# A change to a kernel

A Trainium2 kernel in raw Bass. Each change is traced through the code before it is run; then its result is given, and at the end why.

## The inputs

From the reference program:

~~~python
D_MODEL = 1024
BATCH = 1
SEQ = 256
DEPTH = 1
D_A = D_MODEL
K_A = 3
D_B = D_MODEL
K_B = 31
N_MEM = 256
N_HEADS = 4
HEAD_DIM = D_MODEL // N_HEADS
D_ATT = N_HEADS * HEAD_DIM
N_BRANCH = 3
D_FF = 2816
K_F = 3
EPS = 1e-6
IN_SPLITS = (3 * D_A, 3 * D_A + 2 * D_B, 3 * D_A + 2 * D_B + D_ATT)
D_IN = 3 * D_A + 2 * D_B + D_ATT + N_BRANCH * D_MODEL
DEPTH_2 = 2
GRID_W = 64
HEAD_DIM_2 = 64
Q_BLOCK = 128
ROPE_THETA = 10000.0
A_HEADS = 8
A_KV_HEADS = 2
B_HEADS = 8
B_Q_RANK = 384
B_KV_RANK = 256
B_NOPE = 64
B_ROPE = 32
B_V = 64
C_HEADS = 16
C_WIN_ROWS = 8
C_WIN_COLS = 16
D_FF_2 = 4 * D_MODEL
A_Q = A_HEADS * HEAD_DIM_2
A_KV = A_KV_HEADS * HEAD_DIM_2
EVEN_SPLITS = (A_Q, A_Q + A_KV, A_Q + 2 * A_KV, A_Q + 2 * A_KV + B_Q_RANK,
               A_Q + 2 * A_KV + B_Q_RANK + B_KV_RANK)
EVEN_IN = A_Q + 2 * A_KV + B_Q_RANK + B_KV_RANK + B_ROPE
MIX_WIDTH = A_HEADS * HEAD_DIM_2 + B_HEADS * B_V
C_WIDTH = C_HEADS * HEAD_DIM_2
N_EVEN = (DEPTH_2 + 1) // 2
def setup_inputs(seed=0):
    out = dict(first_inputs(seed))
    for name, value in second_inputs(seed + 1).items():
        if name != "x":
            out[name + "_2"] = value
    return out
def setup_inputs(seed=0):
    import zlib
    import numpy as np
    out = dict(_drawn_inputs(seed))
    spreads = {}
    factors = {'norm_mem_g': 8.0,
     'b_gate': 8.0,
     'conv_b_bias': 3.004,
     'ln_b_g': 6.469,
     'ln_b_b': 6.22,
     'norm_ffn_g': 3.825,
     'norm_mix_2': 3.0,
     'ev_a_q_norm_2': 8.0,
     'ev_a_k_norm_2': 8.0,
     'ev_b_q_norm_2': 8.0,
     'ev_b_kv_norm_2': 8.0,
     'od_rpb_2': 5.035}
    for name, (base, spread) in spreads.items():
        noise = np.random.default_rng([zlib.crc32(name.encode()), seed]).standard_normal(out[name].shape)
        drawn = base * np.exp(spread * noise) if base else spread * noise
        out[name] = __import__('jax').numpy.asarray(drawn.astype(out[name].dtype))
    for name, factor in factors.items():
        out[name] = (out[name] * factor).astype(out[name].dtype)
    return out
~~~

## The kernel

This version passes the check below. Parts that the changes do not touch are left out, as marked.

~~~python
from contextlib import ExitStack
import concourse.bass as bass
from concourse import mybir
F32 = mybir.dt.float32
F32R = mybir.dt.float32r
ACT = mybir.ActivationFunctionType
ALU = mybir.AluOpType
AX = mybir.AxisListType
P = 128
S = 256
T = S // P
D = 1024
KD = D // P
EPS = 1e-6
R = 3
# ... lines 16 to 22 stand in the diff
D_FF2 = 4096
FP = D_FF2 // 256
MEM_HEADS, MEM_HD = 4, 256
A_HEADS, A_KV, B_HEADS, HD = 8, 2, 8, 64
B_NOPE, B_ROPE = 64, 32
# ... lines 28 to 30 left out
Z_K, Z_V, Z_CQ, Z_CKV, Z_KR = 512, 640, 768, 1152, 1408
C_HEADS = 16
GRID_W = 64
RPB_H, RPB_W = 15, 31
# ... lines 35 to 41 stand in the diff
G_F2A = G_EVO + 4
G_QK = G_F2A + 2 * FP
G_V, G_ODO = G_QK + 8, G_QK + 12
G_F2B = G_ODO + 4
G_END = G_F2B + 2 * FP
LOW4 = {0: 1, 1: 1, 2: 1, 3: 1}
# ... lines 48 to 55 stand in the diff
    ("ev_tr", {0: 3, 1: 3, 2: 3, 3: 2}), ("att2", HEADS16), ("ev_out", LOW4),
    ("n_ffn2a", LOW4), ("ffn2a", HIGH4), ("n_mix2b", LOW4),
    ("qk", {0: 2, 1: 2, 2: 2, 3: 2}), ("v", HIGH4), ("att3", HEADS16), ("od_out", LOW4),
    ("n_ffn2b", LOW4), ("ffn2b", HIGH4),
]
def earlier_bank_uses():
    count, uses = [0] * 8, {}
    for name, used in PHASES:
        uses[name] = list(count)
        for bank, n in used.items():
# ... lines 66 to 74 stand in the diff
            return ctx.enter_context(nc.sbuf_tensor(name, shape, dt))
        def sem(name):
            return ctx.enter_context(nc.semaphore(name))
        raw = sb("raw", [P, R, SLOT])
        whi = sb("whi", [P, R, SLOT], F32R)
        wlo = sb("wlo", [P, R, SLOT], F32R)
        p_hi = sb("p_hi", [P, KD * S], F32R)
        p_lo = sb("p_lo", [P, KD * S], F32R)
        q_hi = sb("q_hi", [P, KD * S], F32R)
        q_lo = sb("q_lo", [P, KD * S], F32R)
        x = sb("x", [P, T, D])
        xn = sb("xn", [P, T, D])
        kreg = sb("kreg", [P, 2048])
# ... lines 88 to 91 left out
        UP = K_B - 1 + S
# ... lines 93 to 95 left out
        cwf = sb("cwf", [P, K_F * FT])
        ident = sb("ident", [P, P])
        mean_w = sb("mean_w", [P, P])
        stat = sb("stat", [P, 260])
        ps = ctx.enter_context(nc.psum_tensor("ps", [P, 8, BW], F32))
# ... lines 101 to 111 left out
        def bank(b, a=0, z=BW):
            return ps[:, b, a:z]
        mem_rows = merged[:, :].rearrange("p (t n) -> p t n", t=T)
        vec_rows = gates[0:NV, 0:D]
        cwf_rows = gates[0:FT, D:D + K_F * P]
        uglu = misc[:, 0:KD * UP].rearrange("p (c n) -> p c n", c=KD)
        conv = misc[:, KD * UP:KD * UP + KD * S]
        v_tok = vreg[:, :].rearrange("p (t n) -> p t n", t=T)
# ... lines 120 to 140 left out
        lo_ready = sem("lo_ready")
        slot_used = sem("slot_used")
        bank_read = [sem(f"bank_read{b}") for b in range(8)]
        mem_in, x_in, vec_in, cwf_in = sem("mem_in"), [sem(f"x_in{t}") for t in range(T)], sem("vec_in"), sem("cwf_in")
        gain_in, rope_in, rpb_in = sem("gain_in"), sem("rope_in"), sem("rpb_in")
        const_ready = sem("const_ready")
        vec_tr = sem("vec_tr")
        norm_sq, norm_ms, norm_r = sem("norm_sq"), sem("norm_ms"), sem("norm_r")
        norm_xn, norm_tr, norm_hi = sem("norm_xn"), sem("norm_tr"), sem("norm_hi")
        glu, conv_tap, pool_tap = sem("glu"), sem("conv_tap"), sem("pool_tap")
# ... lines 151 to 169 left out
        def heads_mem():
            units = [dict(q=(qreg[:, BW * h:BW * h + BW], P, BW), k=(kreg[:, BW * h:BW * h + BW], P, BW),
                          v=v_tok[:, :, h * MEM_HD:(h + 1) * MEM_HD], rows=(slice(0, P),),
                          chunks=(((0, 0), (S, S)),)) for h in range(MEM_HEADS)]
            return units
        def heads_even():
# ... lines 176 to 180 left out
            units += [dict(q=(kreg[0:B_QK, BW * c:BW * c + BW], B_QK, BW), k=(vreg[0:B_QK, BW * c:BW * c + BW], B_QK, BW),
# ... lines 182 to 184 left out
        def heads_odd():
            both = (slice(0, HD), slice(HD, P))
            return [dict(q=(qreg[:, S * c:S * c + S], P, S), k=(kreg[:, S * c:S * c + S], P, S),
                         v=v_tok[:, :, P * c:P * c + P].rearrange("p t (h n) -> p t h n", h=2), rows=both,
# ... lines 189 to 197 left out
        def unit_parts(u, unit, H):
# ... lines 199 to 202 left out
            def v_place(part):
                if H == 1:
                    return part[:, UNIT_V:UNIT_V + T * S].rearrange("p (t n) -> p t n", t=T)
                return part[:, UNIT_V:UNIT_V + T * 256].rearrange("p (t h n) -> p t h n", t=T, h=4)[:, :, 0:3:2, 0:HD]
            return qk, (unit["v"], v_place(hi_part), v_place(lo_part))
# ... lines 208 to 215 stand in the diff
                    sp.wait_ge(lo_ready, g - R + 1 + R * i)
                sp.dma_start(raw[:, g % R, 0:kk * n].rearrange("p (k n) -> p k n", k=kk),
                             src).then_inc(raw_in[g % R], 16)
            def cols(w, c0):
# ... lines 220 to 234 stand in the diff
            with sp.Fori(0, 4) as i:
                for j in range(3):
                    load(G_GATE + j, cols("w_in", (6 + j) * D + 256 * i), KD, i)
            for g0, w in ((G_AO, "w_a_out"), (G_ATT, "w_att_out"), (G_BO, "w_b_out")):
                for i in range(4):
                    load(g0 + i, cols(w, 256 * i), KD)
            for i in range(4):
                load(G_WO + i, rows("w_o", 2 * i, 2), 2)
            load(G_FFN1, cols("w_up", 0), KD)
            load(G_FFN1 + 1, cols("w_up", D_FF), KD)
            with sp.Fori(0, FG - 1) as i:
                load(G_FFN1 + 2, cols("w_up", 256 * i + 256), KD, i)
                load(G_FFN1 + 3, cols("w_up", D_FF + 256 * i + 256), KD, i)
                load(G_FFN1 + 4, rows("w_down", 2 * i, 2), 2, i)
            load(G_EV - 1, rows("w_down", 2 * FG - 2, 2), 2)
            for i in range(8):
                load(G_EV + i, rows("ev_w_in", i, 1), 1)
            for i in range(3):
                load(G_UQ + i, rows("uq", i, 1), 1)
            load(G_UKV, rows("ukv", 0, 2), 2)
            for i in range(4):
                load(G_EVO + i, rows("ev_w_out", 2 * i, 2), 2)
            def ffn2(g0, up, down):
                load(g0, cols(up, 0), KD)
                with sp.Fori(0, (FP - 1) // 3) as i:
                    for j in range(3):
                        load(g0 + 1 + 2 * j, cols(up, 768 * i + 256 * (j + 1)), KD, 2 * i)
                        load(g0 + 2 + 2 * j, rows(down, 6 * i + 2 * j, 2), 2, 2 * i)
                load(g0 + 2 * FP - 1, rows(down, 2 * FP - 2, 2), 2)
            ffn2(G_F2A, "up_a", "down_a")
            with sp.Fori(0, 2) as i:
                for j in range(3):
                    load(G_QK + j, cols("od_w_qkv", 768 * i + 256 * j), KD, i)
            for i in range(6, 8):
                load(G_QK + i, cols("od_w_qkv", 256 * i), KD)
            for i in range(4):
                load(G_V + i, d["od_w_qkv"].rearrange("(k p) n -> p k n", p=P)[:, 2 * i:2 * i + 2, 2 * D:3 * D], 2)
            for i in range(4):
                load(G_ODO + i, rows("od_w_out", 2 * i, 2), 2)
            ffn2(G_F2B, "up_b", "down_b")
            out_v = out.rearrange("(t p) n -> p t n", p=P)
            for t in range(T):
                sp.wait_ge(fin_x, T + t + 1)
                sp.dma_start(out_v[:, t, :], x[:, t, :]).then_inc(out_done, 16)
            sp.wait_ge(out_done, 16 * T)
        @block.gpsimd
        def _(pool):
            pool.dma_start(cwf_rows.rearrange("c (k p) -> c k p", k=K_F),
                           d["conv_ffn_w"].rearrange("k (c p) -> c k p", p=P)).then_inc(cwf_in, 16)
            nc.gpsimd.memset(ident[:, :], 0.0).then_inc(const_ready, 1)
            nc.gpsimd.memset(mean_w[:, :], 1.0 / D)
            nc.gpsimd.memset(mhalf, -0.5)
            pool.wait_ge(const_ready, 1)
            nc.gpsimd.affine_select(out=ident[:, :], in_=ident[:, :], compare_op=ALU.not_equal, fill=1.0, base=0,
                                    pattern=[[-1, P]], channel_multiplier=1).then_inc(const_ready, 1)
            nc.gpsimd.memset(uglu[:, :, 0:K_B - 1], 0.0).then_inc(glu, 1)
# ... lines 291 to 298 left out
            def lower(places):
                for src, up, low in places:
                    last = nc.gpsimd.tensor_tensor(out=low, in0=src, in1=up.bitcast(F32), op=ALU.subtract)
                return last
            def attention(name):
                units, H, u0, n0, scale, biased, k = ATT[name]
                if H == 1:
                    for part, u in (("qk", 0), ("v", 0), ("qk", 1), ("qk", 2), ("v", 1), ("qk", 3), ("v", 2), ("v", 3)):
                        pool.wait_ge(qk_hi if part == "qk" else v_hi, u + 1)
                        qk, v = unit_parts(u, units[u], H)
                        if part == "qk":
# ... lines 310 to 312 left out
                        if part == "qk" and u == 3:
# ... lines 314 to 323 left out
                        u = (i - 2) // H
                        pool.wait_ge(v_hi, u0 + u + 1)
                        lower([unit_parts(u, units[u], H)[1]]).then_inc(v_lo, 1)
            inverse_root(0)
# ... lines 328 to 334 stand in the diff
                    src, w = misc[:, c * UP + k:c * UP + k + S], gain(V_CONVB + k, c)
                    if k == 0:
                        nc.gpsimd.tensor_scalar(dst, src, w, gain(V_CBIAS, c), ALU.mult, ALU.add).then_inc(pool_tap, 1)
                    else:
# ... lines 339 to 342 left out
                        pool.wait_ge(pool_tap, taps)
                        nc.gpsimd.tensor_tensor(out=dst, in0=dst, in1=tap, op=ALU.add).then_inc(pool_tap, 1)
# ... lines 345 to 368 left out
            for h in range(C_HEADS):
# ... lines 370 to 372 left out
                for c0, base, sign in ((0, 8, 1), (16, 7 - 16, -1)):
                    for half in range(2):
                        part = bias[64 * half:64 * half + 64, h, :, c0:c0 + 48]
                        pool.wait_ge(bias_step, steps)
                        nc.gpsimd.affine_select(out=part, in_=part, compare_op=ALU.is_ge, fill=NEG, base=base,
# ... lines 378 to 386 left out
        def _(act):
            def hi(g, i=0):
                if isinstance(i, int):
                    g, i = g + R * i, 0
                    if g >= G_END:
                        return
                act.wait_ge(raw_in[g % R], 16 * (g // R + 1) + 16 * i)
                if g >= R:
                    act.wait_ge(slot_used, g - R + 1 + R * i)
# ... lines 396 to 401 stand in the diff
                    t, m = b // 2, b % 2
                    half = slice(BW * m, BW * m + BW)
                    last = nc.scalar.activation(xn[:, t, half], src[:, t, half], ACT.Square,
                                                accum_out=ss[:, T * n + t, m:m + 1])
                    if m:
                        last.then_inc(norm_sq, 1)
            def norm_upper(name, dst):
                m = TNORMS.index(name)
                for c in range(KD):
                    act.wait_ge(norm_tr, 4 * m + c // 2 + 1)
                    nc.scalar.activation(dst[:, c * S:(c + 1) * S], bank(c // 2, c % 2 * S, c % 2 * S + S), ACT.Copy,
                                         scale=gain(TGAIN[m], c)).then_inc(norm_hi, 1)
            def split_upper(unit_places):
                for src, upper, _lower in unit_places:
                    last = nc.scalar.activation(upper, src, ACT.Copy)
# ... lines 417 to 427 left out
            def zeros_beside_values(parts):
                for part in parts:
                    gap = part[:, UNIT_V:UNIT_V + T * 256].rearrange("p (t n) -> p t n", t=T)[:, :, HD:P]
                    nc.scalar.activation(gap, ident[:, :].rearrange("p (t n) -> p t n", t=T), ACT.Copy,
                                         scale=0.0).then_inc(v_zero, 1)
            def attention(name, late=None):
                units, H, u0, n0, scale, biased, k = ATT[name]
                N = H * len(units)
                for i in range(N + 3):
# ... lines 437 to 450 left out
                    if 2 <= i < N + 2:
# ... lines 452 to 454 left out
                        nc.scalar.activation(unit_hi[i % 2][:, PT], bank(2 + i % 2), ACT.Copy).then_inc(at_h, 1)
                    if H == 2 and i % 2 and (i + 1) // 2 + 1 < len(units):
                        queries_keys(name, (i + 1) // 2 + 1)
                    if H == 1 and i == 1:
                        queries_keys(name, 3)
                    if i >= (2 if H == 2 else 4) and (i - 2) % H == 0 and (i - 2) // H < len(units):
                        values(name, (i - 2) // H)
# ... lines 462 to 478 stand in the diff
                act.wait_ge(slot_used, G_UGQ + 2 + 3 * i)
                act.wait_ge(glu, i + 1)
                nc.scalar.activation(work[:, 832:1344], bank(1), ACT.Sigmoid).then_inc(bank_read[1], 1)
                hi(G_UGQ + 4, i)
# ... lines 483 to 502 stand in the diff
                nc.scalar.activation(work[:, 832:1344], bank(0), ACT.Copy).then_inc(bank_read[0], 1)
                hi(G_CVB + 3, i)
                hi(G_CVB + 4, i)
                act.wait_ge(bank_read[2], USES["cvb"][2] + 1 + i)
                nc.scalar.activation(q_hi[:, bass.ds(BW * i, BW)], work[:, 1860:2372], ACT.Copy).then_inc(an_hi, 1)
                hi(G_CVB + 5, i)
            with act.Fori(0, 4) as i:
                for j in range(3):
                    act.wait_ge(slot_used, G_GATE + j + 1 + 3 * i)
# ... lines 512 to 516 left out
                    hi(G_GATE + j + 3, i)
            hi(G_AO + 3)
            queries_keys("att1", 0)
            values("att1", 0)
            for i in range(1, 4):
                hi(G_AO + i + 3)
            act.wait_ge(slot_used, G_AO + 4)
# ... lines 524 to 530 left out
            for c in range(KD):
                nc.scalar.activation(conv[:, c * S:(c + 1) * S], conv[:, c * S:(c + 1) * S], ACT.Silu,
                                     scale=gain(V_LNG, c), bias=gain(V_LNB, c)).then_inc(ln_y, 1)
                if c % 4 == 3:
                    act.wait_ge(ln_y, c + 1)
                    nc.scalar.activation(q_hi[:, 1024 * (c // 4):1024 * (c // 4) + 1024],
                                         conv[:, 1024 * (c // 4):1024 * (c // 4) + 1024], ACT.Copy).then_inc(ln_hi, 1)
                    hi(G_ATT + 3 + c // 4)
            hi(G_ATT + 5)
            hi(G_ATT + 6)
            for i in range(4):
                act.wait_ge(mg, 4 + i + 1)
                nc.scalar.activation(p_hi[:, BW * i:BW * (i + 1)], merged[:, BW * i:BW * (i + 1)],
                                     ACT.Copy).then_inc(mg_hi, 1)
                hi(G_BO + i + 3)
            for i in range(3):
                hi(G_WO + i + 3)
            def after_product(name, phase, dst=None, b0=4):
                squares(name, x, lambda b: act.wait_ge(bank_read[b0 + b], USES[phase][b0 + b] + 1))
                if dst is not None:
                    norm_upper(name, dst)
            after_product("n_ffn", "w_o", p_hi)
            hi(G_WO + 6)
            def last_tap(i, part, b, n):
                act.wait_ge(slot_used, n)
# ... lines 556 to 565 left out
            def u_upper(n):
                act.wait_ge(f_u, n)
                nc.scalar.activation(q_hi[:, 0:BW], work[:, 1536:2048], ACT.Copy).then_inc(f_hi, 1)
# ... lines 569 to 574 left out
            with act.Fori(0, FG - 1) as i:
# ... lines 576 to 580 left out
                act.wait_ge(slot_used, G_FFN1 + 5 + 3 * i)
# ... lines 582 to 584 left out
            squares("n_mix2a", x, lambda b: act.wait_ge(fin_x, b // 2 + 1))
# ... lines 586 to 589 left out
            act.wait_ge(slot_used, G_EV + 8)
            for b in (5, 2):
                nc.scalar.activation(z[:, b // 3, 480 * (b % 3):480 * (b % 3) + 480], bank(b, 0, 480),
                                     ACT.Copy).then_inc(bank_read[b], 1)
# ... lines 594 to 608 left out
            nc.scalar.activation(z[:, 0, Z_CKV:Z_KR], z[:, 0, Z_CKV:Z_KR], ACT.Copy, scale=lat[:, 2:3]).then_inc(l_x, 1)
# ... lines 610 to 615 left out
            act.wait_ge(slot_used, G_UQ + 3)
            for b in range(4):
                nc.scalar.activation(qb[:, b // 2, 384 * (b % 2):384 * (b % 2) + 384], bank(b, 0, 384),
                                     ACT.Copy).then_inc(bank_read[b], 1)
            hi(G_UQ + 4)
            hi(G_UQ + 5)
            act.wait_ge(slot_used, G_UKV + 1)
            for b in range(4):
                nc.scalar.activation(kvb[:, b // 2, BW * (b % 2):BW * (b % 2) + BW], bank(4 + b),
                                     ACT.Copy).then_inc(bank_read[4 + b], 1)
            hi(G_UQ + 6)
            for i in range(11):
# ... lines 628 to 637 left out
                nc.scalar.activation(dst, src, ACT.Copy).then_inc(bank_read[b], 1)
# ... lines 639 to 649 left out
            def group(k, n, slot, up, i=0):
                act.wait_ge(slot_used, up + 1 + 6 * i)
# ... lines 652 to 656 left out
                nc.scalar.activation(q_hi[:, BW * slot:BW * slot + BW], work[:, 1024:1536], ACT.Copy).then_inc(f2_hi, 1)
# ... lines 658 to 669 left out
            for i in range(8):
                act.wait_ge(slot_used, G_QK + i + 1)
# ... lines 672 to 682 left out
            def after_values():
                act.wait_ge(slot_used, G_V + 4)
                queries_keys("att3", 1)
                for b in range(4):
                    nc.scalar.activation(v_tok[:, b // 2, BW * (b % 2):BW * (b % 2) + BW], bank(4 + b),
                                         ACT.Copy).then_inc(bank_read[4 + b], 1)
# ... lines 689 to 700 left out
        def _(dve):
            def lo(g, i=0):
                if isinstance(i, int):
                    g, i = g + R * i, 0
                    if g >= G_END:
                        return
                dve.wait_ge(hi_ready, g + 1 + R * i)
                nc.vector.tensor_tensor(wlo[:, g % R, :], raw[:, g % R, :], whi[:, g % R, :].bitcast(F32),
                                        ALU.subtract).then_inc(lo_ready, 1)
# ... lines 710 to 716 left out
            def normalise(name, src, with_stats=True):
                n, m = NORMS.index(name), TNORMS.index(name)
                for t in range(T):
                    if with_stats:
                        mean_square(n, t)
                for t in range(T):
                    dve.wait_ge(norm_r, T * n + t + 1)
                    nc.vector.tensor_scalar(xn[:, t, :], src[:, t, :], rr[:, T * n + t:T * n + t + 1], None,
                                            ALU.mult).then_inc(norm_xn, 1)
            def norm_lower(name, hi_part, lo_part):
                m = TNORMS.index(name)
                for c in range(KD):
                    dve.wait_ge(norm_hi, KD * m + c // 2 * 2 + 2)
                    last = nc.vector.scalar_tensor_tensor(
                        out=lo_part[:, c * S:(c + 1) * S], in0=bank(c // 2, c % 2 * S, c % 2 * S + S),
                        scalar=gain(TGAIN[m], c), in1=hi_part[:, c * S:(c + 1) * S].bitcast(F32),
                        op0=ALU.mult, op1=ALU.subtract)
                    if c % 2:
                        last.then_inc(bank_read[c // 2], 1)
            def residual(name, k, g_end, b0=4):
                dve.wait_ge(rows_done, k + 1)
                for b in range(4):
                    if b == 2:
                        mean_square(NORMS.index(name), 0)
                        dve.wait_ge(slot_used, g_end)
# ... lines 742 to 744 left out
            def residual_norm(name, k, g_end, b0=4):
                residual(name, k, g_end, b0)
                normalise(name, x, False)
                norm_lower(name, p_hi, p_lo)
            def attention(name):
# ... lines 750 to 789 left out
                    if name == "att1":
                        layer_norm_scales(i)
                for b in range(4):
                    dve.wait_ge(o_hi, 4 * k + b + 1)
# ... lines 794 to 804 stand in the diff
                if part == 0:
                    dve.wait_ge(glu, glu_at)
                    nc.vector.tensor_copy(work[:, 0:UP], misc[:, bass.ds(c * UP, UP)]).then_inc(conv_tap, 1)
                    nc.vector.tensor_copy(work[:, UP:UP + K_B], vec[:, bass.ds(c * NV + V_CONVB, K_B)])\
                        .then_inc(conv_tap, 1)
                    dve.wait_ge(conv_tap, base + 2)
                for k in (range(0, 8), range(8, 16), range(16, 24), range(24, K_B))[part]:
                    src, w = work[:, k:k + S], work[:, UP + k:UP + k + 1]
                    if k < 2:
                        nc.vector.tensor_scalar(acc[k], src, w, None, ALU.mult).then_inc(conv_tap, 1)
                    else:
                        dve.wait_ge(conv_tap, base + k + 1)
                        nc.vector.scalar_tensor_tensor(out=acc[k % 2], in0=src, scalar=w, in1=acc[k % 2],
                                                       op0=ALU.mult, op1=ALU.add).then_inc(conv_tap, 1)
                if part == 3:
                    dve.wait_ge(conv_tap, base + TAPS - 1)
# ... lines 821 to 827 stand in the diff
                dst = misc[:, bass.ds(2 * UP * i, 2 * UP)].rearrange("p (b n) -> p b n", b=2)[:, :, K_B - 1:UP]
# ... lines 829 to 848 stand in the diff
                dve.wait_ge(bank_read[0], USES["cvb"][0] + 1 + i)
                dve.wait_ge(slot_used, G_CVB + 2 + 3 * i)
                nc.vector.tensor_tensor(gcv[:, :, K_A - 1:K_A - 1 + S], ps[:, 1, :].rearrange("p (b n) -> p b n", b=2),
                                        work[:, 832:1344].rearrange("p (b n) -> p b n", b=2),
                                        ALU.mult).then_inc(bank_read[1], 1)
                lo(G_CVB + 3, i)
                dve.wait_ge(bank_read[1], USES["cvb"][1] + 1 + i)
# ... lines 856 to 866 left out
                lo(G_CVB + 4, i)
                dve.wait_ge(slot_used, G_CVB + 3 + 3 * i)
                dve.wait_ge(ca_step, 2 * K_A * i + 2 * K_A + 1)
                nc.vector.tensor_tensor(ca, bank(2), ca, ALU.mult).then_inc(bank_read[2], 1)
                lo(G_CVB + 5, i)
                dve.wait_ge(an_hi, i + 1)
                nc.vector.tensor_tensor(q_lo[:, bass.ds(BW * i, BW)], ca, q_hi[:, bass.ds(BW * i, BW)].bitcast(F32),
# ... lines 874 to 886 stand in the diff
            for i in range(4):
                dve.wait_ge(slot_used, G_AO + i + 1)
                nc.vector.tensor_tensor(merged[:, BW * i:BW * (i + 1)], bank(i), gate_of(0, i),
                                        ALU.mult).then_inc(bank_read[i], 1)
                lo(G_AO + i + 3)
# ... lines 892 to 894 left out
            def layer_norm_scales(i):
# ... lines 896 to 898 left out
                elif i == 4:
                    dve.wait_ge(ln_r, 1)
                    for t in range(T):
                        last = nc.vector.tensor_scalar(ln_diag[:, P * t:P * t + P], ident[:, :], ln_rs[:, t:t + 1],
                                                       float(D), ALU.mult, ALU.mult)
# ... lines 904 to 908 left out
            lo(G_ATT + 3)
            def merge(j, g0, count, between):
                for i in range(4):
                    dve.wait_ge(slot_used, g0 + i + 1)
                    nc.vector.tensor_tensor(gate_of(j, i), bank(i), gate_of(j, i), ALU.mult).then_inc(bank_read[i], 1)
                    dve.wait_ge(bank_read[i], USES[count][i] + 1)
# ... lines 915 to 917 left out
            def during_att_out(i):
                if i:
                    lo(G_ATT + 3 + i)
                if i < 2:
                    dve.wait_ge(ln_hi, i + 1)
                    half = slice(1024 * i, 1024 * (i + 1))
                    nc.vector.tensor_tensor(q_lo[:, half], conv[:, half], q_hi[:, half].bitcast(F32),
                                            ALU.subtract).then_inc(ln_lo, 1)
            def merged_lower(i):
                dve.wait_ge(mg_hi, i + 1)
                nc.vector.tensor_tensor(p_lo[:, BW * i:BW * (i + 1)], merged[:, BW * i:BW * (i + 1)],
                                        p_hi[:, BW * i:BW * (i + 1)].bitcast(F32), ALU.subtract).then_inc(mg_lo, 1)
            def during_b_out(i):
# ... lines 931 to 934 left out
                lo(G_BO + i + 3)
# ... lines 936 to 941 left out
            def other_taps(i, part, n):
                dve.wait_ge(f_y, n + 1)
                for m in range(4):
# ... lines 945 to 950 left out
                    last = nc.vector.scalar_tensor_tensor(out=dst, in0=bank(part, S * h, S * h + S - back), scalar=w,
# ... lines 952 to 954 left out
                last.then_inc(bank_read[part], 1)
# ... lines 956 to 993 left out
            dve.wait_ge(slot_used, G_EV + 8)
# ... lines 995 to 1000 left out
            NH = A_HEADS + A_KV
# ... lines 1002 to 1011 left out
            for c in range(5):
                dve.wait_ge(l_hi, min(c // 2 * 2 + 2, 5))
                last = nc.vector.scalar_tensor_tensor(
# ... lines 1015 to 1025 left out
            for t in range(T):
                for h0, nh, g in ((0, A_HEADS, gq), (A_HEADS, A_KV, gk)):
                    part = z[:, t, HD * h0:HD * (h0 + nh)].rearrange("p (h n) -> p h n", h=nh)
# ... lines 1029 to 1032 left out
            def rotate(part, nh, width, cos, sin, m1, m2, step, done, free=0, pairs=None):
                if free:
                    dve.wait_ge(done, free)
# ... lines 1036 to 1042 left out
                nc.vector.tensor_tensor(side(two, 1), side(part, 0), side(sin_b, 1), ALU.mult).then_inc(step[0], 1)
                dve.wait_ge(step[0], step[1])
                if nh == NH:
# ... lines 1046 to 1049 left out
                    part, one, two = part[:, A_HEADS:NH, :], one[:, A_HEADS:NH, :], two[:, A_HEADS:NH, :]
                nc.vector.tensor_tensor(part, one, two, ALU.add).then_inc(done, 1)
# ... lines 1052 to 1083 left out
            def group(k, n, slot, up, i=0):
# ... lines 1085 to 1090 left out
                nc.vector.tensor_tensor(q_lo[:, BW * slot:BW * slot + BW], work[:, 1024:1536],
                                        q_hi[:, BW * slot:BW * slot + BW].bitcast(F32), ALU.subtract).then_inc(f2_lo, 1)
# ... lines 1093 to 1118 left out
        def _(pe):
# ... lines 1120 to 1125 left out
            def to_channels(g, b, pair, i=0, after=None, low=0):
                pe.wait_ge(lo_ready, g + 1 + R * i)
                r = g % R
                for h in range(2):
                    for k in range(KD):
                        if after and h == 0 and k % 2 == 0:
                            free(low + k // 2, USES[after][low + k // 2] + 1)
                        at = slice(256 * k + P * h, 256 * k + P * h + P)
                        ins = three_passes(bank(b, S * h, S * h + S), (whi[:, r, at], wlo[:, r, at]),
                                           [a[:, S * k:S * k + S] for a in pair], True, k == 0, k == KD - 1)
                ins.then_inc(slot_used, 1)
            def to_rows(g, tiles, pair, k0, b0, nb, n, first, last, i=0, signal=False):
                pe.wait_ge(lo_ready, g + 1 + R * i)
                r = g % R
                for t in range(T):
                    for k in range(tiles):
                        at = S * (k0 + k) + P * t
                        for m in range(nb):
                            c0 = k * nb * n + m * n
                            ins = three_passes(bank(b0 + nb * t + m, 0, n), (whi[:, r, c0:c0 + n], wlo[:, r, c0:c0 + n]),
                                               [a[:, at:at + P] for a in pair], False,
                                               first and k == 0, last and k == tiles - 1)
                    if signal and t == 0:
                        ins.then_inc(rows_done, 1)
                ins.then_inc(slot_used, 1)
            def free(b, n):
                if n > 0:
                    pe.wait_ge(bank_read[b], n)
            def transpose_norm(name):
                m = TNORMS.index(name)
                for b in range(4):
                    free(b, USES[name][b])
                for t in range(T):
                    pe.wait_ge(norm_xn, T * m + t + 1)
                    for c in range(KD):
                        last = nc.tensor.transpose(bank(c // 2, c % 2 * S + P * t, c % 2 * S + P * t + P),
                                                   xn[:, t, P * c:P * c + P], ident[:, :])
                        if t == T - 1 and c % 2:
                            last.then_inc(norm_tr, 1)
# ... lines 1165 to 1172 left out
            def scores(name, i):
# ... lines 1174 to 1180 left out
                parts = unit_sides(u, H)
# ... lines 1182 to 1188 left out
            def attention(name):
                units, H, u0, n0, scale, biased, k = ATT[name]
                N = H * len(units)
                for i in range(2, N + 4):
# ... lines 1193 to 1195 left out
                    if 2 <= i < N + 2:
                        b = 2 + i % 2
                        free(b, USES[name][b] + (i - 2) // 2)
                        pe.wait_ge(at_p, n - 1)
                        for m in range(2):
                            for t in range(T):
                                ins = nc.tensor.transpose(bank(b, S * m + P * t, S * m + P * t + P),
                                                          prob[:, (i - 2) % 3, t, P * m:P * m + P], ident[:, :])
                        ins.then_inc(at_t, 1)
                    if i >= 4:
                        v, b = i - 4, 2 + i % 2
                        u, h = v // H, v % H
                        if i == 4:
                            if H == 2:
                                pe.wait_ge(v_zero, 4 * k)
                            for high in range(4, 8):
                                free(high, USES[name][high])
                        pe.wait_ge(v_lo, u0 + u + 1)
                        free(b, USES[name][b] + v // 2 + 1)
# ... lines 1215 to 1234 left out
            p_pair, q_pair = (p_hi, p_lo), (q_hi, q_lo)
            pe.wait_ge(const_ready, 2)
            pe.wait_ge(vec_in, 16)
            for c in range(KD):
# ... lines 1239 to 1263 stand in the diff
                            pe.wait_ge(glu, 1 + i)
                        elif phase == "cvb" and j == 0:
                            pe.wait_ge(bank_read[0], USES["cvb"][0] + i)
                        else:
                            pe.wait_ge(bank_read[j], USES[phase][j] + i)
                        to_channels(g0 + j, j, p_pair, i)
            for i in range(4):
                free(i, USES["a_out"][i])
                if i == 0:
                    pe.wait_ge(an_lo, 4)
# ... lines 1274 to 1281 stand in the diff
                                        start=c == 0, stop=c == KD - 1)
            last.then_inc(ln_mean, 1)
            scores("att1", 1)
            attention("att1")
            free(3, USES["att_out"][3])
# ... lines 1287 to 1291 left out
            for i in range(4):
                free(i, USES["att_out"][i])
                if i == 3:
                    pe.wait_ge(ln_z, 1)
                to_channels(G_ATT + i, i, p_pair, 0, "att1" if i == 0 else None, 4)
            pe.wait_ge(ln_lo, 2)
            for i in range(4):
                free(i, USES["b_out"][i])
                to_channels(G_BO + i, i, q_pair)
            for b in range(4, 8):
                free(b, USES["w_o"][b])
            for i in range(4):
                pe.wait_ge(mg_lo, i + 1)
                to_rows(G_WO + i, 2, p_pair, 2 * i, 4, 2, BW, i == 0, i == 3, 0, i == 3)
            transpose_norm("n_ffn")
            def gate_up(n, g, i=0, after=None):
                for part in range(2):
                    if not after or part:
                        free(part, USES["ffn1"][part] + n + i)
                    to_channels(g + part, part, p_pair, i, after if part == 0 else None)
            gate_up(0, G_FFN1, 0, "n_ffn")
            for b in range(4, 8):
                free(b, USES["ffn1"][b])
            def ffn1_round(i):
# ... lines 1316 to 1318 left out
                to_rows(G_FFN1 + 4, 2, q_pair, 0, 4, 2, BW, first, False, i)
            ffn1_round(0)
            with pe.Fori(1, FG - 1) as i:
                ffn1_round(i)
            pe.wait_ge(f_lo, FG)
            to_rows(G_EV - 1, 2, q_pair, 0, 4, 2, BW, False, True, 0, True)
            transpose_norm("n_mix2a")
            ready_low("n_mix2a")
            for b in (4, 5):
                free(b, USES["ev_in"][b])
# ... lines 1329 to 1411 left out
def rope_table():
# ... lines 1413 to 1415 left out
    parts = []
# ... lines 1417 to 1421 left out
    return np.ascontiguousarray(np.concatenate(parts, axis=1).astype(np.float32))
# ... lines 1423 to 1453 left out
~~~

## The check

Each version is built for the chip and then run in the instruction-level simulator with its race detector on. The run must end, and the outputs must be finite and agree with the reference within bounds. A version can fail by a data race, a semaphore race, a deadlock, NaN or inf, wrong values, a read of memory that it has not written, or a refusal by the build. The simulator fills memory that was never written with NaN and refuses most reads of bytes that still belong to an earlier tile. The race detector takes semaphore waits and drains, with what follows from them, as order. Queue order serves between TensorE's matmuls and transposes, except in the row-tile case below; on another engine it does not order a compute instruction's write after an earlier compute instruction's read, whatever the distance. It also counts as data races, when nothing orders them, two engines on one PSUM bank and 32-partition quadrant, reads included; two matmuls from different row tiles of one tiling mode into one bank and quadrant; and two Pool instructions in which different Q7 cores both read or both write the same 16 partitions, the cores being counted from each operand's start partition. A wait on an engine's compute instruction covers its earlier compute instructions. Most reads of SBUF or PSUM bytes last written under another tensor's name are refused, padding included.

## Change 1, to the kernel above

~~~diff
--- before.py
+++ after.py
@@ -16,7 +16,7 @@
 SLOT = 2048
 BW = 512
 K_A, K_B, K_F = 3, 31, 3
-CONV_DVE = 6
+CONV_POOL = 2
 D_FF = 2816
 FG = D_FF // 256
 FT = 2 * D_FF // P
@@ -35,7 +35,7 @@
 NEG = -1.0e30
 V_CONVB, V_CONVA, V_MIX, V_MEM, V_GATE, V_CBIAS, V_LNG, V_LNB, V_FFN = 0, 31, 34, 35, 36, 39, 40, 41, 42
 V_MIX2, V_FFN2, V_LAT, NV = 43, 45, 47, 48
-G_UGQ, G_KV, G_CVB, G_GATE, G_AO, G_ATT, G_BO, G_WO = 0, 12, 20, 32, 44, 48, 52, 56
+G_KV, G_UGQ, G_CVB, G_GATE, G_AO, G_ATT, G_BO, G_WO = 0, 8, 20, 32, 44, 48, 52, 56
 G_FFN1 = 60
 G_EV = G_FFN1 + 3 * FG
 G_UQ, G_UKV, G_EVO = G_EV + 8, G_EV + 11, G_EV + 12
@@ -48,8 +48,8 @@
 HIGH4 = {4: 1, 5: 1, 6: 1, 7: 1}
 HEADS16 = {2: 8, 3: 8, **HIGH4}
 PHASES = [
-    ("setup", {0: 1}), ("n_mix", LOW4), ("ugq", {1: 4, 2: 4}), ("setup2", {3: 1}), ("n_mem", LOW4),
-    ("kv", {**LOW4, **HIGH4}), ("cvb", {0: 4, 1: 4, 2: 4}), ("gate", {0: 4, 1: 4, 2: 4}),
+    ("setup", {0: 1}), ("n_mem", LOW4), ("kv", {**LOW4, **HIGH4}), ("setup2", {3: 1}), ("n_mix", LOW4),
+    ("ugq", {1: 4, 2: 4}), ("cvb", {0: 4, 1: 4, 2: 4}), ("gate", {0: 4, 1: 4, 2: 4}),
     ("a_out", LOW4), ("att1", {2: 2, 3: 2, **HIGH4}), ("att_out", LOW4), ("b_out", LOW4),
     ("w_o", HIGH4), ("n_ffn", LOW4), ("ffn1", {0: FG, 1: FG, **HIGH4}), ("n_mix2a", LOW4),
     ("ev_in", {0: 1, 1: 1, 2: 1, 3: 1, 4: 1, 5: 1}), ("lat", {0: 1, 1: 1, 2: 1}), ("uq", LOW4), ("ukv", HIGH4),
@@ -66,9 +66,9 @@
             count[bank] += n
     return uses
 USES = earlier_bank_uses()
-NORMS = ["n_mix", "n_mem", "n_ffn", "fin1", "n_mix2a", "n_ffn2a", "n_mix2b", "n_ffn2b", "fin2"]
-TNORMS = ["n_mix", "n_mem", "n_ffn", "n_mix2a", "n_ffn2a", "n_mix2b", "n_ffn2b"]
-TGAIN = [V_MIX, V_MEM, V_FFN, V_MIX2, V_FFN2, V_MIX2 + 1, V_FFN2 + 1]
+NORMS = ["n_mem", "n_mix", "n_ffn", "fin1", "n_mix2a", "n_ffn2a", "n_mix2b", "n_ffn2b", "fin2"]
+TNORMS = ["n_mem", "n_mix", "n_ffn", "n_mix2a", "n_ffn2a", "n_mix2b", "n_ffn2b"]
+TGAIN = [V_MEM, V_MIX, V_FFN, V_MIX2, V_FFN2, V_MIX2 + 1, V_FFN2 + 1]
 def two_blocks(nc, d, out):
     with ExitStack() as ctx:
         def sb(name, shape, dt=F32):
@@ -208,8 +208,6 @@
         @block.sync
         def _(sp):
             x_rows = d["x"].rearrange("(t p) n -> p t n", p=P)
-            for t in range(T):
-                sp.dma_start(x[:, t, :], x_rows[:, t, :]).then_inc(x_in[t], 16)
             def load(g, src, kk, i=0):
                 n = src.shape[-1]
                 if g >= R or not isinstance(i, int):
@@ -220,15 +218,16 @@
                 return d[w].rearrange("(k p) n -> p k n", p=P)[:, :, bass.ds(c0, 256)]
             def rows(w, k0, kk):
                 return d[w].rearrange("(k p) n -> p k n", p=P)[:, bass.ds(k0, kk), :]
-            for j, c0 in enumerate((3 * D, 4 * D, 5 * D)):
-                load(G_UGQ + j, cols("w_in", c0), KD)
-            with sp.Fori(1, 4) as i:
+            for i in range(3):
+                load(G_KV + i, cols("w_kv", 256 * i), KD)
+            for t in range(T):
+                sp.dma_start(x[:, t, :], x_rows[:, t, :]).then_inc(x_in[t], 16)
+            load(G_KV + 3, cols("w_kv", 256 * 3), KD)
+            for i in range(4):
+                load(G_KV + 4 + i, d["w_kv"].rearrange("(k p) n -> p k n", p=P)[:, 2 * i:2 * i + 2, D:2 * D], 2)
+            with sp.Fori(0, 4) as i:
                 for j, c0 in enumerate((3 * D, 4 * D, 5 * D)):
                     load(G_UGQ + j, cols("w_in", c0 + 256 * i), KD, i)
-            for i in range(4):
-                load(G_KV + i, cols("w_kv", 256 * i), KD)
-            for i in range(4):
-                load(G_KV + 4 + i, d["w_kv"].rearrange("(k p) n -> p k n", p=P)[:, 2 * i:2 * i + 2, D:2 * D], 2)
             with sp.Fori(1, 5) as i:
                 for j, c0 in enumerate((D, 2 * D, 0)):
                     load(G_CVB + j, cols("w_in", c0 - 256 + 256 * i), KD, i - 1)
@@ -328,7 +327,7 @@
             inverse_root(1)
             pool.wait_ge(norm_tr, 8)
             steps = taps = 0
-            for c in range(CONV_DVE, KD):
+            for c in range(CONV_POOL):
                 pool.wait_ge(glu, 2 + c // 2)
                 dst = conv[:, c * S:(c + 1) * S]
                 for k in range(K_B):
@@ -396,6 +395,8 @@
                 nc.scalar.activation(whi[:, g % R, :], raw[:, g % R, :], ACT.Copy).then_inc(hi_ready, 1)
             def squares(name, src, ready=None):
                 n = NORMS.index(name)
+                if name == "n_mix":
+                    act.wait_ge(norm_tr, 4 * TNORMS.index("n_mem") + 4)
                 for b in range(2 * T):
                     if ready:
                         ready(b)
@@ -462,17 +463,31 @@
                 act.wait_ge(at_v, n0 + N)
                 for b in range(4):
                     nc.scalar.activation(p_hi[:, BW * b:BW * (b + 1)], bank(4 + b), ACT.Copy).then_inc(o_hi, 1)
+            act.dma_start(mem_rows, d["mem"].rearrange("(t p) n -> p t n", p=P)).then_inc(mem_in, 16)
             act.dma_start(vec_rows, d["vecs"]).then_inc(vec_in, 16)
-            act.dma_start(mem_rows, d["mem"].rearrange("(t p) n -> p t n", p=P)).then_inc(mem_in, 16)
-            squares("n_mix", x, lambda b: act.wait_ge(x_in[b // 2], 16))
+            squares("n_mem", mem_rows, lambda b: act.wait_ge(mem_in, 16))
             act.wait_ge(vec_tr, 1)
             nc.scalar.activation(vec[:, :], bank(0, 0, KD * NV), ACT.Copy).then_inc(bank_read[0], 1)
             act.wait_ge(bank_read[0], 1)
-            norm_upper("n_mix", p_hi)
+            norm_upper("n_mem", q_hi)
             hi(0)
             hi(1)
             hi(2)
-            squares("n_mem", mem_rows, lambda b: act.wait_ge(mem_in, 16))
+            squares("n_mix", x, lambda b: act.wait_ge(x_in[b // 2], 16))
+            for i in range(4):
+                act.wait_ge(slot_used, G_KV + i + 1)
+                nc.scalar.activation(kreg[:, BW * i:BW * (i + 1)], bank(i), ACT.Copy).then_inc(bank_read[i], 1)
+                hi(G_KV + i + 3)
+            act.wait_ge(vec_tr, 2)
+            nc.scalar.activation(cwf[:, :], bank(3, 0, K_F * FT), ACT.Copy).then_inc(bank_read[3], 1)
+            norm_upper("n_mix", p_hi)
+            for i in range(4):
+                if i == 3:
+                    act.wait_ge(slot_used, G_KV + 8)
+                    for b in range(4):
+                        nc.scalar.activation(v_tok[:, b // 2, BW * (b % 2):BW * (b % 2) + BW], bank(4 + b),
+                                             ACT.Copy).then_inc(bank_read[4 + b], 1)
+                hi(G_KV + 7 + i)
             U = USES["ugq"]
             with act.Fori(0, 4) as i:
                 hi(G_UGQ + 3, i)
@@ -483,20 +498,6 @@
                 act.wait_ge(slot_used, G_UGQ + 3 + 3 * i)
                 nc.scalar.activation(qreg[:, bass.ds(BW * i, BW)], bank(2), ACT.Copy).then_inc(bank_read[2], 1)
                 hi(G_UGQ + 5, i)
-            act.wait_ge(vec_tr, 2)
-            nc.scalar.activation(cwf[:, :], bank(3, 0, K_F * FT), ACT.Copy).then_inc(bank_read[3], 1)
-            norm_upper("n_mem", q_hi)
-            for i in range(4):
-                act.wait_ge(slot_used, G_KV + i + 1)
-                nc.scalar.activation(kreg[:, BW * i:BW * (i + 1)], bank(i), ACT.Copy).then_inc(bank_read[i], 1)
-                hi(G_KV + i + 3)
-            for i in range(4):
-                if i == 3:
-                    act.wait_ge(slot_used, G_KV + 8)
-                    for b in range(4):
-                        nc.scalar.activation(v_tok[:, b // 2, BW * (b % 2):BW * (b % 2) + BW], bank(4 + b),
-                                             ACT.Copy).then_inc(bank_read[4 + b], 1)
-                hi(G_KV + 7 + i)
             with act.Fori(0, 4) as i:
                 act.wait_ge(slot_used, G_CVB + 1 + 3 * i)
                 act.wait_ge(bank_read[1], USES["cvb"][1] + i)
@@ -794,11 +795,17 @@
                     nc.vector.tensor_tensor(p_lo[:, BW * b:BW * (b + 1)], bank(4 + b),
                                             p_hi[:, BW * b:BW * (b + 1)].bitcast(F32),
                                             ALU.subtract).then_inc(bank_read[4 + b], 1)
-            normalise("n_mix", x)
-            norm_lower("n_mix", p_hi, p_lo)
+            normalise("n_mem", mem_rows)
+            norm_lower("n_mem", q_hi, q_lo)
             lo(0)
             lo(1)
             lo(2)
+            normalise("n_mix", x)
+            for i in range(4):
+                lo(G_KV + 3 + i)
+            norm_lower("n_mix", p_hi, p_lo)
+            for i in range(4, 8):
+                lo(G_KV + 3 + i)
             acc = [work[:, 320:576], work[:, 576:832]]
             TAPS = K_B + 3
             def conv_part(c, base, part, glu_at):
@@ -821,7 +828,12 @@
                     nc.vector.scalar_tensor_tensor(
                         out=conv[:, bass.ds(c * S, S)], in0=acc[0], scalar=vec[:, bass.ds(c * NV + V_CBIAS, 1)],
                         in1=acc[1], op0=ALU.add, op1=ALU.add).then_inc(conv_tap, 1)
-            def ugq(i, parts=()):
+            parts_left = [(c, part) for c in range(CONV_POOL, KD) for part in range(4)]
+            def conv_parts(count):
+                for _ in range(count):
+                    c, part = parts_left.pop(0)
+                    conv_part(c, (c - CONV_POOL) * TAPS, part, 2 + c // 2)
+            def ugq(i, count):
                 lo(G_UGQ + 3, i)
                 dve.wait_ge(bank_read[1], USES["ugq"][1] + 1 + i)
                 sig = work[:, 832:1344].rearrange("p (b n) -> p b n", b=2)
@@ -829,20 +841,13 @@
                 nc.vector.tensor_tensor(dst, ps[:, 0, :].rearrange("p (b n) -> p b n", b=2), sig,
                                         ALU.mult).then_inc(glu, 1)
                 lo(G_UGQ + 4, i)
-                for part in parts[:1]:
-                    conv_part(0, 0, part, 2)
+                conv_parts(count // 2)
                 lo(G_UGQ + 5, i)
-                for part in parts[1:]:
-                    conv_part(0, 0, part, 2)
-            ugq(0)
-            normalise("n_mem", mem_rows)
-            ugq(1, (0, 1))
-            ugq(2, (2, 3))
-            ugq(3)
-            norm_lower("n_mem", q_hi, q_lo)
-            for i in range(8):
-                lo(G_KV + 3 + i)
-                conv_part(1 + i // 4, TAPS * (1 + i // 4), i % 4, 3)
+                conv_parts(count - count // 2)
+            ugq(0, 0)
+            ugq(1, 1)
+            ugq(2, 3)
+            ugq(3, 3)
             gcv = work[:, 1344:1860].rearrange("p (b n) -> p b n", b=2)
             ca = work[:, 1860:2372]
             def branch_a(i):
@@ -874,13 +879,11 @@
                                         ALU.subtract).then_inc(an_lo, 1)
             for i in range(4):
                 branch_a(i)
-                conv_part(3, 3 * TAPS, i, 3)
+                conv_parts(2)
             for i in range(4):
                 for j in range(3):
                     lo(G_GATE + 3 + j, i)
-                    if j:
-                        c = 4 + i // 2
-                        conv_part(c, c * TAPS, 2 * (i % 2) + j - 1, 4)
+                    conv_parts(min(len(parts_left), 1))
             conv_t = conv.rearrange("p (c n) -> p c n", c=KD)
             def gate_of(j, i):
                 return gates[:, j * KD * S + BW * i:j * KD * S + BW * (i + 1)]
@@ -1239,25 +1242,24 @@
                 last = nc.tensor.transpose(bank(0, NV * c, NV * (c + 1)), vec_rows[:, P * c:P * c + P],
                                            ident[0:NV, 0:NV])
             last.then_inc(vec_tr, 1)
+            transpose_norm("n_mem")
+            phases = (("ugq", G_UGQ), ("cvb", G_CVB), ("gate", G_GATE))
+            for i in range(4):
+                free(i, USES["kv"][i])
+                to_channels(G_KV + i, i, q_pair, 0, "n_mem" if i == 0 else None)
+            free(3, USES["setup2"][3])
+            pe.wait_ge(cwf_in, 16)
+            for k in range(K_F):
+                last = nc.tensor.transpose(bank(3, FT * k, FT * (k + 1)), cwf_rows[:, P * k:P * k + P],
+                                           ident[0:FT, 0:FT])
+            last.then_inc(vec_tr, 1)
             transpose_norm("n_mix")
-            phases = (("ugq", G_UGQ), ("cvb", G_CVB), ("gate", G_GATE))
-            def memory():
-                pe.wait_ge(cwf_in, 16)
-                for k in range(K_F):
-                    last = nc.tensor.transpose(bank(3, FT * k, FT * (k + 1)), cwf_rows[:, P * k:P * k + P],
-                                               ident[0:FT, 0:FT])
-                last.then_inc(vec_tr, 1)
-                pe.wait_ge(glu, 5)
-                transpose_norm("n_mem")
-                for i in range(4):
-                    free(i, USES["kv"][i])
-                    to_channels(G_KV + i, i, q_pair, 0, "n_mem" if i == 0 else None)
-                for i in range(4):
-                    to_rows(G_KV + 4 + i, 2, q_pair, 2 * i, 4, 2, BW, i == 0, i == 3)
+            for i in range(4):
+                to_rows(G_KV + 4 + i, 2, q_pair, 2 * i, 4, 2, BW, i == 0, i == 3)
             ready_low("n_mix")
             for phase, g0 in phases:
                 if phase == "cvb":
-                    memory()
+                    pe.wait_ge(glu, 5)
                 with pe.Fori(0, 4) as i:
                     for j in range(3):
                         if phase == "ugq" and j == 0:
@@ -1274,8 +1276,8 @@
                 if i == 3:
                     scores("att1", 0)
                 to_channels(G_AO + i, i, q_pair)
-            pe.wait_ge(conv_tap, (K_B + 3) * CONV_DVE)
-            pe.wait_ge(pool_tap, K_B * (KD - CONV_DVE))
+            pe.wait_ge(conv_tap, (K_B + 3) * (KD - CONV_POOL))
+            pe.wait_ge(pool_tap, K_B * CONV_POOL)
             free(7, USES["att1"][7])
             for c in range(KD):
                 last = nc.tensor.matmul(bank(7, 0, S), mean_w[:, :], conv[:, S * c:S * c + S],
~~~

### Trace

1. Hunks in order.
   - `CONV_DVE = 6` becomes `CONV_POOL = 2`.
   - Weight groups: KV at 0..7, UGQ at 8..19. CVB stays at 20.
   - PHASES becomes setup, n_mem, kv, setup2, n_mix, ugq, cvb. NORMS, TNORMS and TGAIN swap their first two entries.
   - SP reorders the weight loads and the `x` loads.
   - Pool convolves channels 0..1.
   - ACT swaps its `mem` and `vecs` DMAs, does n_mem first, and moves the kreg, cwf and v_tok copies before ugq. `squares` gains a `norm_tr` wait.
   - DVE normalises n_mem first and convolves channels 2..7 through `parts_left`.
   - PE runs n_mem, kv channels, cwf transposes, n_mix, kv rows, ugq, then `wait_ge(glu, 5)` before cvb. The `conv_tap` and `pool_tap` totals change.

2. Bank counts by hand.
   - USES n_mem = {0:1, others 0}. kv low = 2,1,1,1 and high 0. setup2[3]=2. n_mix = 3,2,2,3. ugq = 4,3,3,4. cvb = 4,7,7.
   - Bank 0 increments: vec copy 1, n_mem `norm_lower` 2, kreg copy 3, n_mix `norm_lower` 4.
   - Bank 1: n_mem 1, kreg 2, n_mix 3, sigmoids/products by ugq 4..7.
   - Bank 3: n_mem 1, kreg 2, cwf 3, n_mix 4.
   Each threshold meets its reader: `free(3, USES["setup2"][3])` asks for 2, the kreg copy, and `transpose_norm("n_mix")` asks bank 3 for 3, the cwf copy.

3. Is the weight ring still in one order on all four queues?
   - SP: KV 0,1,2, then x, 3, 4..7, then `Fori(0, 4)` on 8,9,10 + 3i, ending at 19, then 20. At g=8, i=0 the load waits `lo_ready` 6 and goes to slot 2.
   - ACT: `hi` 0,1,2; 3..6; `hi(G_KV + 7 + i)` 7..10; loop 11,12,13 up to 20,21,22; then `G_CVB + 3` = 23.
   - DVE: 0,1,2; 3..6; `range(4, 8)` gives 7..10; ugq 11..22.
   - PE: 0..3, 4..7, 8..19.
   For `hi(11)` the wait is `raw_in[2]` at 16*(3+1)=64. Loads 2, 5, 8, 11 in that slot make four, so the value is exact. At i=3 it is 112, load 20.

4. Can the first phases block in a circle?
   - ACT after `hi(2)` runs `squares("n_mix")`. It needs `x_in` and `norm_tr` 4. The x DMAs follow loads 0..2, which wait for nothing, and PE gives 4 after n_mem.
   - DVE `normalise("n_mix")` needs `norm_sq` and Pool's root, neither dependent on `lo(3)`.
   - `hi(6)` waits `slot_used` 4. PE group 3 needs `lo_ready` 4, and `lo(3)` needs `hi(3)`, which waits `slot_used` 1.
   - PE then waits for bank 3 at 2 (ACT kreg i=3, before `hi(6)`), transposes cwf and raises `vec_tr` to 2. ACT copies. PE's n_mix transposes need `norm_xn` 3 and 4, already queued before DVE's `lo(3)`.
   - Group 4 needs `lo(4)`, within 3..6. `norm_lower("n_mix")` waits on ACT's `norm_upper`, which waits only for PE's n_mix transposes. Then `hi(7)` needs `slot_used` 5, and at i=3 ACT waits 8: group 7 needs `lo(7)`, whose `hi(7)` was issued at i=0.
   Every edge points backwards, so no cycle appears.

5. Is `xn` overwritten while PE still reads n_mem's rows? ACT waits `norm_tr, 4 * TNORMS.index("n_mem") + 4` = 4. The fourth increment is on the last transpose at t=1. DVE rewrites `xn` after `norm_r` for n_mix, downstream of ACT's squares. That settles both writers.

6. The operand pairs: n_mem fills q and n_mix fills p. PE kv uses `q_pair` and ugq uses `p_pair`. Group 0 has `"n_mem"` as `after`, freeing each bank before its k pair. p is guarded by `ready_low("n_mix")`, whose body is left out. The next writer of q is ACT in cvb; it has already waited `slot_used, G_KV + 8`, covering every PE read of q.

7. The ugq phase.
   - PE j=0 waits glu 1+i. Pool's memset gives 1 and DVE gives 2..5. DVE's first increment follows the sigmoid, which waited glu 1, so the increments are ordered.
   - DVE waits `bank_read[1]` 3+1+i = 4. The sigmoid waited `slot_used` G_UGQ+2, so bank 0 is complete too.
   - Could cvb overwrite bank 0 or `work[:, 832:1344]` before DVE's last product? `pe.wait_ge(glu, 5)` now stands at cvb's head, and ACT's cvb copy waits on a `slot_used` that PE gives after it.

8. Convolution parts: 6*4 = 24.
   - ugq takes 0,1,3,3 = 7: (2,0); (2,1),(2,2),(2,3); (3,0),(3,1),(3,2).
   - branch_a takes 8: (3,3),(4,0) first and (5,1),(5,2) last. The gate loop takes (5,3), then channels 6 and 7: 9, total 24, with `min` stopping the rest.
   - Glu thresholds: channel 2 wants 3, which DVE itself gave in ugq(1) before the part. Channel 4 wants 4, when 5 is already there. No self-block.
   - Bases: (c-2)*34 = 0, 34, ..., 170. Per channel 2 copies, 31 taps and 1 final make 34. PE waits 34*6=204.
   - Reuse of `work[:, 0:UP]`: part 3 waits base+33 before the final add, covering all taps' reads. The new accumulator write waits base+2 of the next channel, past the previous final add.

9. Pool takes channels 0 and 1 with glu 2, the first product. Previously its channels needed glu 5, so it can now run beside ugq. It reads `misc` channels 0..1 while DVE writes 2..7, disjoint, and writes conv columns 0..511 while DVE writes from 512. Its gains in `vec` were written before `bank_read[0]` 1, which PE awaited before the transposes behind `norm_tr` 8. Where `tap` lives is left out; the retained `pool.wait_ge(norm_tr, 8)` still means both norms have left `xn`. `pool_tap` total: 31*2=62 matches PE's wait.

10. Setup rows: `vec_rows` and `cwf_rows` sit in gates, first rewritten in the gate phase, after ACT waited `vec_tr` 2. `mem_rows` in merged is guarded by `mem_in` for squares, and DVE follows `norm_sq`. No operand has a new kind of memory or engine.

11. Weighing. Counts, ring order and the moved glu wait all agree. The riskiest new access is Pool's earlier convolution with its unseen scratch, closed as far as printed by `norm_tr` 8 and `glu` 2. Next is the `xn` rewrite, closed by the `norm_tr` wait in `squares`. The forecast is a pass, with residual doubt in the omitted lines.

Verdict before the run: it passes the check (chance of passing: 88 in 100).

### Result

The version passed the check. It also gave the right result on a Trainium2 chip.

## Why change 1 passed

A near version failed with a data race:

~~~text
PsumBankConflict: PSUM bank conflict (core 0): PE WRITE(ps) and the earlier DVE READ(ps) both use PSUM bank 0, partitions 0-31, and nothing orders them: the earlier instruction is DVE instruction #87 and engine PE is only synchronized with DVE instructions through #86.
Prior Instruction I-2729 : DVE TensorTensor wait:S[bank_read1]>=7 out=[dt.float32@misc_set+1746:[[4336, 128], [286, 2], [1, 256]]] in=[dt.float32@ps_set:[[4096, 128], [1, 512]], dt.float32@work_set+832:[[2560, 128], [1, 512]]] op=AluOpType.mult  update:S[glu]++1
[cut]
~~~

From that version to this one:

~~~diff
--- before.py
+++ after.py
@@ -1259,4 +1259,6 @@
             ready_low("n_mix")
             for phase, g0 in phases:
+                if phase == "cvb":
+                    pe.wait_ge(glu, 5)
                 with pe.Fori(0, 4) as i:
                     for j in range(3):
~~~

The bank count does not protect bank 0 at the change from ugq to cvb. PHASES lists ugq as `{1: 4, 2: 4}`, and DVE's GLU product reads `ps[:, 0, :]` but raises only `glu`. `bank_read[0]` reaches 4 through the `vec` copy, n_mem, kv and n_mix, so cvb's first `pe.wait_ge(bank_read[0], USES["cvb"][0] + i)` asks for 4 and is met before ugq starts.

In the old kernel `pe.wait_ge(glu, 5)` stood inside `memory()`. The change deletes that function and puts the wait at the head of cvb. The Pool memset gives 1 and four products give 5, so PE cannot rewrite bank 0 before the last product has read it.

The near version lacks exactly this wait. Its message names DVE #87, a multiply waiting `S[bank_read1]>=7` and writing `misc_set+1746`. At i=3 the wait is 3+1+3 = 7 and the offset 2·286·3+30 = 1746, so it is the last product. PE was ordered only through #86. The PE instruction is not shown; it is likely cvb's first matmul into bank 0. The checker's rule on two engines in one bank and 32-partition quadrant decides, and the Trainium skill's page on PSUM states the same hazard for the chip.

The trace in hindsight. The forecast was right. Step 7 decided it: it asked whether cvb could overwrite bank 0 before DVE's last product and closed that with `pe.wait_ge(glu, 5)`. Two details are false. Step 1 says "The `conv_tap` and `pool_tap` totals change", but only their expressions do: before and after the change they come to 34·6 = 204 and 31·2 = 62. Step 2 says "sigmoids/products by ugq 4..7". Only ACT's four sigmoids raise `bank_read[1]` to 7; the products raise `glu`. The other counts hold on a recount: 24 parts, `conv_tap` 204, `pool_tap` 62, and raw thresholds 64 and 112. Step 11 ranked Pool's scratch and `xn` as riskiest, although the near run shows that bank 0 was the fragile place. Step 6 leaned on the unseen `ready_low` body, step 9 on the unseen place of `tap`, and step 10 on gate writers that are not printed. The pass reports no fault at any of them.

To carry over. When a reordering of phases deletes a helper that holds waits, list each wait and find its new home. Where a phase reads a PSUM bank but raises another semaphore than that bank's counter, check that the next writer of the bank waits for that other semaphore's last value, or for a signal that follows from it.
